# A change to a kernel

A Trainium2 kernel in raw Bass. Each change is traced through the code before it is run; then its result is given, and at the end why.

## The inputs

From the reference program:

~~~python
D_MODEL = 1024
BATCH = 1
SEQ = 512
DEPTH = 1
N_HEADS_A = 8
HEAD_DIM_A = 64
N_IDX_HEADS = 16
IDX_DIM = 64
TOPK_MAX = 256
N_HEADS_B = 8
QK_NOPE_DIM = 64
QK_ROPE_DIM = 32
V_DIM_B = 64
Q_LORA = 384
KV_LORA = 256
D_MIX = N_HEADS_A * HEAD_DIM_A + N_HEADS_B * V_DIM_B
D_FF = 2816
ROPE_THETA = 10000.0
EPS = 1e-6
Q_BLOCK = 128
PROJ_SIZES = (
    N_HEADS_A * HEAD_DIM_A,
    HEAD_DIM_A,
    HEAD_DIM_A,
    N_IDX_HEADS * IDX_DIM,
    IDX_DIM,
    N_IDX_HEADS,
    Q_LORA,
    KV_LORA,
    QK_ROPE_DIM,
)
D_PROJ = sum(PROJ_SIZES)
CTX_LEN = 256
GRID_W = 64
D_CONV = 1024
CONV_W = 3
N_Q_HEADS = 8
N_KV_HEADS = 2
HEAD_DIM = 128
GROUP = N_Q_HEADS // N_KV_HEADS
N_MOD = 9
Q_W = N_Q_HEADS * HEAD_DIM
KV_W = N_KV_HEADS * HEAD_DIM
PIECE_WIDTHS = (D_CONV, D_CONV, D_CONV, Q_W, KV_W, KV_W, 2 * D_MODEL)
D_IN = int(sum(PIECE_WIDTHS))
SPLITS = tuple(int(s) for s in np.cumsum(PIECE_WIDTHS)[:-1])
_drawn_inputs = setup_inputs
def setup_inputs(seed=0):
    out = dict(first_inputs(seed))
    for name, value in second_inputs(seed + 1).items():
        if name != "x":
            out[name + "_2"] = value
    return out
def setup_inputs(seed=0):
    import zlib
    import numpy as np
    out = dict(_drawn_inputs(seed))
    spreads = {}
    factors = {'g_q_lat': 5.279,
     'g_kv_lat': 3.717,
     'ctx_2': 8.0,
     'c_ctx_2': 3.475,
     'b_mod_2': 2.702,
     'norm1_g_2': 3.57,
     'norm3_g_2': 3.589,
     'q_norm_g_2': 8.0,
     'k_norm_g_2': 8.0}
    for name, (base, spread) in spreads.items():
        noise = np.random.default_rng([zlib.crc32(name.encode()), seed]).standard_normal(out[name].shape)
        drawn = base * np.exp(spread * noise) if base else spread * noise
        out[name] = __import__('jax').numpy.asarray(drawn.astype(out[name].dtype))
    for name, factor in factors.items():
        out[name] = (out[name] * factor).astype(out[name].dtype)
    return out
~~~

## The kernel

This version passes the check below. Parts that the changes do not touch are left out, as marked.

~~~python
import concourse.bass as bass
from concourse import mybir
from contextlib import ExitStack
P = 128
F32 = mybir.dt.float32
F32R = mybir.dt.float32r
ACT = mybir.ActivationFunctionType
ALU = mybir.AluOpType
AX = mybir.AxisListType
ds = bass.ds
T, TC, D, DFF = 512, 256, 1024, 2816
KD = D // P
# ... lines 13 to 25 left out
W_IN_TILES = ([("qi", j, 640 + j * P) for j in range(8)] + [("misc", 0, None), ("kv", 0, 512)]
              + [("qa", j, j * P) for j in range(4)] + [("lat", j, 1744 + j * P) for j in range(5)])
MISC = ((1664, 64, 0), (2384, 32, 64), (1728, 16, 96))
assert sum(CHUNKS) * P == DFF
# ... lines 30 to 39 left out
        self.sem, self.n, self.turn = sem, 0, 0
# ... lines 41 to 46 left out
def build(nc, inp, out):
    ctx = ExitStack()
    with ctx:
        def sb(name, shape, dt=F32, st=ctx):
            return st.enter_context(nc.sbuf_tensor(name, shape, dt))
        def sem(name):
            return ctx.enter_context(nc.semaphore(name))
        X = sb("X", [P, KD, T])
        xg = ExitStack()
        XG = sb("XG", [P, KD, T], F32, xg)
        xg.close()
        NH = sb("NH", [P, KD, T + TC], F32R)
        nf = ExitStack()
        NLF = sb("NLF", [P, KD, T + TC], F32, nf)
        nf.close()
        NL = sb("NL", [P, KD, T + TC], F32R)
        rr = ExitStack()
        RAWR = [sb(f"RAWR{s}", [P, SLOT], F32R, rr) for s in range(2)]
        rr.close()
        RAW = [sb(f"RAW{s}", [P, SLOT]) for s in range(2)]
        wf = ExitStack()
        WHF, WLF = [[sb(f"{x}{s}", [P, SLOT], F32, wf) for s in range(2)] for x in ("WHF", "WLF")]
        wf.close()
        WH = [sb(f"WH{s}", [P, SLOT], F32R) for s in range(2)]
        WL = [sb(f"WL{s}", [P, SLOT], F32R) for s in range(2)]
        ident, ones = sb("ident", [P, P]), sb("ones", [P, P])
# ... lines 73 to 78 stand in the diff
        CV2 = sb("CV2", [P, KD, 2])
        MOD = sb("MOD", [P, NMOD * KD, 2])
        NM, DEN = sb("NM", [P, 4]), sb("DEN", [P, 4])
        GS = sb("GS", [P, 5, KD])
        HG = sb("HG", [P, 3, KD])
# ... lines 84 to 86 left out
        ff = ExitStack()
        spare = ExitStack()
        sb("PAD0", [P, 6 * (T + TC)], F32, spare)
        FS = sb("FS", [P, 3, T], F32, spare)
        spare.close()
# ... lines 92 to 94 left out
        late = ExitStack()
        OUTB = sb("OUTB", [P, NT, D], F32, late)
        late.close()
        MW = [sb(f"MW{s}", [P, KD // 2, 2 * P], F32, ff) for s in range(2)]
        CXIN = sb("CXIN", [P, KD, TC], F32, ff)
        ff.close()
        ld = ExitStack()
        XIN = sb("XIN", [P, T // P, D], F32, ld)
        XSQ = sb("XSQ", [P, T // P, D], F32, ld)
        ld.close()
        st = ExitStack()
        QAR = sb("QAR", [P, 4, T], F32R, st)
        KAR, KAL = sb("KAR", [P, T], F32R, st), sb("KAL", [P, T], F32R, st)
        st.close()
        a1 = ExitStack()
# ... lines 110 to 116 left out
        PERM = NLF[:, 0:2, T:T + TC].rearrange("p a (b c) -> p a b c", b=2)
        M8 = sb("M8", [P, 8], F32, a1)
        WI = sb("WI", [P, NT, IDX_HEADS], F32, a1)
        early = ExitStack()
# ... lines 121 to 124 left out
        early.close()
# ... lines 126 to 128 left out
        a1.close()
        a2 = ExitStack()
        M = sb("M", [P, KD, T], F32, a2)
        GA = sb("GA", [P, KD, T], F32, a2)
        conv = ExitStack()
        YH, YL = sb("YH", [P, KD, T], F32R, conv), sb("YL", [P, KD, T], F32R, conv)
        conv.close()
        mix = ExitStack()
        MH, ML = sb("MH", [P, KD, T], F32R, mix), sb("ML", [P, KD, T], F32R, mix)
        mix.close()
# ... lines 139 to 145 left out
        a2.close()
        PS = ctx.enter_context(nc.psum_tensor("PS", [P, 8 * 512], F32))
        B = [PS[:, i * 512:(i + 1) * 512] for i in range(8)]
        G, U, CG, CU = (B[0], B[2]), (B[1], B[3]), (B[4], B[6]), (B[5], B[7])
# ... lines 150 to 161 left out
        x_loaded = [sem(f"x_loaded{t}") for t in range(NT)]
        c_loaded, v_loaded = sem("c_loaded"), sem("v_loaded")
        tp_done, tp_out = sem("tp_done"), sem("tp_out")
        x_sq, x_rms = sem("x_sq"), sem("x_rms")
        first_loaded, first_hi, first_lo = sem("first_loaded"), sem("first_hi"), sem("first_lo")
        norm_lo2 = sem("norm_lo2")
# ... lines 168 to 173 stand in the diff
        ix_hi, ix_split = sem("ix_hi"), sem("ix_split")
        v_zero, v_mm, v_out = sem("v_zero"), sem("v_mm"), sem("v_out")
        pj_rope, pj_y, pj_cos, pj_sw, pj_rot = (sem(f"pj_{c}") for c in ("rope", "y", "cos", "sw", "rot"))
        pj_key, pj_key_out, pj_query, pj_query_out = (sem(f"pj_{c}") for c in ("key", "key_out", "query", "query_out"))
        pe_query, pe_key, b_zero, px16 = [sem(f"pe_query{i}") for i in range(4)], sem("pe_key"), sem("b_zero"), sem("px16")
        at_s, at_m, at_e, at_r, at_t, at_c = (sem(f"at_{c}") for c in "smertc")
# ... lines 180 to 210 left out
        def loaded(b0, u, i=0):
            return i * 32 + 16 * sum(dmas[(b0 + u) % 2:b0 + u + 1:2])
# ... lines 213 to 232 left out
        assert M0["ffn3"] + NF + 8 == 2 * MOD_PAIRS
# ... lines 234 to 261 left out
        def wait(eng, s, value):
            if value is not None:
                eng.wait_ge(s, value)
        VF, SF = VA[:, :, :].rearrange("p a t -> p (a t)"), SA[:, :, :].rearrange("p a t -> p (a t)")
        norms = []
        class Norm:
            def __init__(self, src, n, tok, gain, dst=None, shift=None, ready=None, early=False, rows=False):
                self.src, self.n, self.tok, self.gain, self.dst, self.shift = src, n, tok, gain, dst, shift
                self.ready = ready
                self.base, self.no = sum(m.n for m in norms if m.applied), sum(not m.rows for m in norms)
                self.rows, self.sq = rows, sum(m.n for m in norms if not m.rows)
# ... lines 273 to 275 left out
                self.lo, self.lo2 = sum(m.n - len(m.pooled) for m in norms if m.dst), sum(len(m.pooled) for m in norms)
                self.mm, self.acc = sum(m.sums for m in norms), sum(m.n - 2 for m in norms if m.early)
                self.low = sum(m.n for m in norms if m.dst)
                self.cols = tok // P
                self.dg = sum(m.cols for m in norms)
# ... lines 281 to 294 left out
        def squares(m, k):
# ... lines 296 to 299 left out
            if m.tok < T:
                return SA[:, k % 2, T:T + TC]
            return VA[:, 0, 0:m.tok] if m.early and k == 0 else SA[:, k % 2, 0:m.tok]
        def x_src(k):
            return X[:, k, :]
        def n_dst(k):
            return NH[:, k, 0:T], NL[:, k, 0:T]
        def items_of(n):
            found = []
            for half, t in enumerate(W_IN_TILES[2 * n:2 * n + 2]):
                name, j = t[0], t[1]
                found += {"qi": [("rope", half, VA[:, half, 0:T])] if name == "qi" else None,
                          "qa": [("rope", half, QA[:, j, :])] if name == "qa" else None,
                          "misc": [("twice", half, VA[:, half, 0:T]), ("kr", half, None), ("wi", half, None)],
                          "kv": [("twice", half, KA[:, :]), ("va", half, None)], "lat": []}[name]
            return found
        ITEMS = [items_of(n) for n in range(10)]
# ... lines 317 to 322 stand in the diff
        NG = len(UNITS) // PER_GROUP
        def q_scores(u):
            kind, h, q = UNITS[u]
            keys = (q + 1) * P
            if kind == "b":
                r = slice(0, P if h % 2 else 96)
# ... lines 329 to 334 left out
        def qa_spare(j):
            return NL[64:128, 2 + 2 * (j % 2):4 + 2 * (j % 2), T:T + TC]
# ... lines 337 to 340 left out
        def pt_of(u):
            kind, h, q = UNITS[u]
            i = q if kind == "b" else h // 2
# ... lines 344 to 352 left out
        INDEX = [(1, h) for h in range(IDX_HEADS)] + \
# ... lines 354 to 356 left out
        IX0 = {n: sum(2 * len(IN_W[m]) for m in IN_W if m < n) for n in range(6, 11)}
        N1 = IX0[10]
        IX_BANK = [(6, 7)[i % 2] if i < IX0[8] else (4, 5)[i % 2] if i >= IX0[9] else (6, 7, 4, 5)[(i - IX0[8]) % 4]
                   for i in range(N1)] + [i % 4 for i in range(len(INDEX) - N1)]
        def ix_before(n):
            found = [i for i in range(n) if INDEX[i][0] == INDEX[n][0]]
            return found[-1] + 1 if found else None
# ... lines 364 to 367 left out
        def ix_bank_free(n):
            found = [i for i in range(n) if IX_BANK[i] == IX_BANK[n]]
            return found[-1] + 1 if found else None
# ... lines 371 to 374 left out
        def low_of(j, q0, q1):
            if q0 == 1:
                return NL[:, 2 + j // 2, T + (j % 2) * P:T + (j % 2 + 1) * P]
# ... lines 378 to 389 left out
        def scaled_by(kind, u):
            return len([x for x in range(u + 1) if by_dve(x) == kind])
# ... lines 392 to 399 left out
        def p_slot2(u):
            return (VA, SA)[u % 4 // 2][:, u % 2, :]
# ... lines 402 to 420 left out
        PX16 = PERM[:, 0, 0, :]
# ... lines 422 to 440 left out
        def c_dst(k):
            return NH[:, k, T:T + TC], NL[:, k, T:T + TC]
# ... lines 443 to 457 left out
        def q_full(i):
            return (VA, SA)[i % 2][:, :, T:T + TC]
        def q_low(i):
            return RAWR[(1 - v2_b % 2, v2_b % 2)[i // 4]][:, (i % 4) * T:(i % 4 + 1) * T]
        def k_low(h):
            return NL[:, 3 * h:3 * h + 3, T:T + TC]
        KXB = [(G, U)[h][k_b % 2] for h in range(KVC)]
        KCB = [B[5][:, h * TC:(h + 1) * TC] for h in range(KVC)]
        def q_bank(i):
            return (G, U)[i % 2][(q_b + i // 2) % 2]
# ... lines 468 to 486 left out
        def _(sp):
# ... lines 488 to 508 left out
            def gate_up(b0, n, wg, cg, wu, cu, m0=None):
                for b, j, s, _ in stage(sp, b0, n):
                    wait(sp, w_lo, after(b, -1))
# ... lines 512 to 516 left out
            def pairs(b0, n, w, k0, kn, c0, straight=False, m0=None):
                for b, j, s, _ in stage(sp, b0, n, straight):
                    if b0 == ba_b and j < 2:
                        sp.wait_ge(at2_s, 16 * (j + 1))
                    wait(sp, w_lo, after(b, -1))
# ... lines 522 to 527 left out
            def ffn(stages, wg, cg, wu, cu, wd, last=False, name=None):
                k0, m0 = 0, M0.get(name)
                for c, (kn, (bg, bd)) in enumerate(zip(CHUNKS, stages)):
# ... lines 531 to 538 left out
            for n in range(10):
# ... lines 540 to 543 left out
                for half, (name, j, c) in enumerate(W_IN_TILES[2 * n:2 * n + 2]):
# ... lines 545 to 547 left out
                if n == 1:
# ... lines 549 to 553 left out
                    sp.dma_start(PERM, inp["perms"].rearrange("p (a b) c -> p a b c", a=2)).then_inc(a_loaded, 16)
# ... lines 555 to 625 left out
        def _(pe):
# ... lines 627 to 664 left out
            def norm_spread(m, banks_free):
                wait(pe, psum_free, banks_free)
# ... lines 667 to 675 left out
            def busy(n):
                for _ in range(n):
                    pe.matmul(B[6][:, 0:P], ident[:, :], ones[:, :], start=True, stop=True)
            def begin(b):
# ... lines 680 to 683 left out
                wait(pe, psum_free, after(b, -1))
            def tile(outs, wt, xs, kn, ready=None, m=None, between=None):
                for k in range(kn):
# ... lines 687 to 689 left out
                    if m is not None:
                        (o,), ((xh, xl),) = outs, xs
                        pe.wait_ge(norm_hi, m.low + k + 1)
# ... lines 693 to 705 left out
            def tiles(outs, wt, xs, kn, ready=None, m=None, within=None, halves=None, between=None):
# ... lines 707 to 709 left out
                for i, k in enumerate(ks):
# ... lines 711 to 716 left out
                    if m is not None:
                        pe.wait_ge(norm_hi, m.low + k + 1)
                    elif ready is not None:
                        pe.wait_ge(ready[0], ready[1] + k + 1)
                    w = [wt(half, k) for half in range(2)]
                    for x, (xh, xl) in enumerate(xs):
# ... lines 723 to 728 left out
                    for x, (xh, xl) in enumerate(xs):
# ... lines 730 to 737 left out
            def gate_up(b0, n, xs, banks, ready, xu=None, ready_u=None, m=None):
                for b, j, s, _ in stage(pe, b0, n, m is norm_x1):
# ... lines 740 to 746 left out
                    else:
# ... lines 748 to 751 left out
                        elif m is not None and isinstance(j, int) and j:
# ... lines 753 to 782 left out
            def pairs(b0, n, xs, banks, kn, ready=None, straight=False, also=None, halves=None, between=None):
                for b, j, s, _ in stage(pe, b0, n, straight):
# ... lines 785 to 803 left out
            xb = [[[G[s][:, :]] for s in range(2)], [[U[s][:, :]] for s in range(2)]]
            xcb = [[[G[s][:, :], CG[s][:, 0:TC]] for s in range(2)], [[U[s][:, :], CU[s][:, 0:TC]] for s in range(2)]]
            XS = [part(NH, NL, 0, T)]
            XCS = XS + [part(NH, NL, T, T + TC)]
            HS = [part(HH, HL, 0, T)]
            HCS = HS + [part(HH, HL, T, T + TC)]
            def ffn(stages, m, h0, xs, hs, banks, last=False):
                for c, (kn, (bg, bd)) in enumerate(zip(CHUNKS, stages)):
# ... lines 812 to 825 left out
            def items(n, i0=0, i1=None):
                for i, (kind, half, _) in list(enumerate(ITEMS[n], ITEM0[n]))[i0:i1]:
                    y = COPY0[n] + COPIED[n].index(half)
                    src = SA[:, y % 2, 0:T]
                    pe.wait_ge(rope_y, y + 1)
                    if i >= 2:
                        pe.wait_ge(rope_out, i - 1)
                    o = B[4 + i % 2]
# ... lines 834 to 843 stand in the diff
                s = v_b % 2
                if t == 0:
                    begin(v_b)
                    pe.wait_ge(norm_lo, norm_kv.lo + 2)
                if t >= 2:
                    pe.wait_ge(v_out, t - 1)
                for k in range(2):
                    xh, xl = (z[:, (3, 7)[k], t * P:(t + 1) * P] for z in (NH, NL))
# ... lines 852 to 856 left out
            def index_pair(n):
                if n == 0:
                    pe.wait_ge(ix_split, 17)
                    pe.wait_ge(rope_out, ITEM0[5])
                if n == IX0[8] + 2:
                    pe.wait_ge(rope_out, ITEM0[10])
                if n == N1:
                    pe.wait_ge(psum_free, v_b)
                for i in (n, n + 1):
                    wait(pe, ix_relu, ix_bank_free(i))
# ... lines 867 to 875 left out
            for n in range(10):
# ... lines 877 to 891 left out
                    c = (half * KD + k) * P
                    return WH[s][:, c:c + P], WL[s][:, c:c + P]
                if n == 0:
                    last = tiles(((G[s][:, :],), (U[s][:, :],)), wt, XS, KD, m=norm_mix)
                for half in range(len(W_IN_TILES[2 * n:2 * n + 2])) if n else ():
                    last = tile(((G, U)[half][s][:, :],), lambda k: wt(half, k), XS, KD, between=index_between(half))
                    if half == 0:
                        if n == 1:
                            pe.wait_ge(a_loaded, 16 * A_LOADS)
                        if len(W_IN_TILES[2 * n:2 * n + 2]) == 2:
                            items(n - 1, 0, 2)
                last.then_inc(pe_done, 1)
            def three(o, wh, wl, xh, xl, first, final):
                pe.matmul(o, wh, xh, start=first, stop=False)
                pe.matmul(o, wh, xl, start=False, stop=False)
                return pe.matmul(o, wl, xh, start=False, stop=final)
            def rope_product(n):
                s = (pj_b + n) % 2
# ... lines 910 to 912 left out
                for k in range(3):
                    c = k * 384 + 256
                    wh, wl = (z[s][:, c:c + P] for z in (WH, WL))
                    last = three(B[6][:, :], wh, wl, NH[:, k, 0:T], NL[:, k, 0:T], k == 0, k == 2)
                last.then_inc(pj_rope, 1)
            def key_product(n, p):
# ... lines 919 to 921 left out
                elif n:
                    pe.wait_ge(pj_key_out, 2)
                elif p:
                    pe.wait_ge(ix_relu, len(INDEX))
                o = key_bank(n, p)
                for k in range(2):
                    c = 1152 + k * 256 + p * P
                    last = three(o[:, :], WH[s][:, c:c + P], WL[s][:, c:c + P],
                                 NH[:, (3, 7)[k], 0:T], NL[:, (3, 7)[k], 0:T], k == 0, k == 1)
                last.then_inc(pj_key, 1)
            def query_product(n, p):
# ... lines 933 to 935 left out
                elif n:
                    pe.wait_ge(pj_query_out, 4 * n - 2)
                for k in range(3):
                    c = k * 384 + p * P
                    wh, wl = (z[s][:, c:c + P] for z in (WH, WL))
                    last = three(B[5 + p][:, :], wh, wl, NH[:, k, 0:T], NL[:, k, 0:T], k == 0, k == 2)
# ... lines 942 to 975 left out
            def turn(u):
# ... lines 977 to 982 left out
                elif u == 1:
# ... lines 984 to 988 left out
            def wo_early(i0, i1):
# ... lines 990 to 992 left out
                elif i0 == 18:
                    pe.wait_ge(at_o, 4)
                s = wo_b % 2
                for i in range(i0, i1):
                    k, x, half = KD // 2 + i // 6, i // 2 % 3, i % 2
                    c = (k * 2 + half) * P
                    pe.matmul(wo_bank[half], (WL if x == 1 else WH)[s][:, c:c + P], (NL if x == 2 else NH)[:, k, 0:T],
                              start=i < 2, stop=False)
            def values_step(j, t):
                g, x = divmod(j, 2)
                if t == 0:
# ... lines 1004 to 1006 left out
                    elif x == 0 and g == 1:
                        pe.wait_ge(pj_rot, 2)
                    elif x == 0:
# ... lines 1010 to 1021 left out
            for n in range(N1, len(INDEX), 2):
                if n == N1 + 2:
                    norm_sums(norm_kv, None, 1)
                elif n == N1 + 4:
# ... lines 1026 to 1031 left out
                elif n == SWAP_AT:
# ... lines 1033 to 1040 left out
            for u in range(-AHEAD, len(UNITS)):
# ... lines 1042 to 1045 left out
                elif u + AHEAD == 10:
                    rope_product(1)
                    key_product(1, 0)
                elif u + AHEAD == 11:
                    query_product(1, 0)
                elif u + AHEAD == 12:
                    rope_swap(1)
                elif u + AHEAD == 14:
                    key_product(1, 1)
                elif u + AHEAD == 15:
                    query_product(1, 1)
                elif u + AHEAD == 16:
# ... lines 1058 to 1067 left out
            def wo_last(k, c0, c1):
                s = wo_b % 2
                for x in range(3):
                    for half in range(2):
                        c = (k * 2 + half) * P
                        last = pe.matmul(wo_bank[half][:, c0:c1], (WL if x == 1 else WH)[s][:, c:c + P],
                                         (NL if x == 2 else NH)[:, k, c0:c1], start=False, stop=k == KD // 2 - 1 and x == 2)
# ... lines 1075 to 1090 left out
            fold(MOD_EARLY, 16 * BOTH, M0["ffn3"], G[1 - ffn3[0][0] % 2])
# ... lines 1092 to 1106 left out
            def key_sums():
                for i in range(2 * KVC):
# ... lines 1109 to 1114 left out
                    pe.matmul(o, ones[:, :], SA[:, h, at], start=True, stop=True).then_inc(hk_mm, 1)
# ... lines 1116 to 1120 left out
            def head_sums(n):
                for i in (2 * n, 2 * n + 1):
                    pe.wait_ge(hn_sq, i + 1)
                    for t in range(NT):
                        last = pe.matmul(B[4][:, i * NT + t:i * NT + t + 1], SA[:, i % 2, t * P:(t + 1) * P],
# ... lines 1126 to 1136 left out
            for n in range(HC // 2 + 1):
# ... lines 1138 to 1140 left out
                for half in range(2):
# ... lines 1142 to 1146 left out
                    else:
                        last = tile([(G, U)[half][s]], wt, XS, KD)
# ... lines 1149 to 1151 left out
                        elif half == 0:
# ... lines 1153 to 1155 left out
            def scores2(u):
# ... lines 1157 to 1163 left out
                elif u == 0:
# ... lines 1165 to 1174 left out
            def values2(t):
# ... lines 1176 to 1179 left out
                for k in range(KD):
                    xh, xl = (z[:, k, c:c + P] for z in (NH, NL))
# ... lines 1182 to 1188 left out
            for t in range(TK // P):
# ... lines 1190 to 1193 left out
                elif t == 5:
# ... lines 1195 to 1235 left out
        def _(act):
            def split(s, at, b):
                act.wait_ge(w_loaded[1 - s], at)
                wait(act, pe_done, after(b, 0))
                act.activation(WH[1 - s][:, :], RAW[1 - s][:, :], ACT.Copy).then_inc(w_hi, 1)
# ... lines 1241 to 1263 left out
            def norm_high(m, k0=0, k1=None):
                if m.dst:
                    for k in range(k0, k1 or m.n):
# ... lines 1267 to 1272 left out
                        else:
                            ins = act.activation(m.dst(k)[0], scaled(m, k), ACT.Copy)
# ... lines 1275 to 1280 left out
            def ctx_work(j):
# ... lines 1282 to 1286 left out
                elif j == 1:
# ... lines 1288 to 1290 left out
                if 0 < j < 3:
                    for n in (2 * j - 2, 2 * j - 1):
                        act.wait_ge(ctx_tp, n + 1)
                        act.activation(CX[:, (n % 2) * 4:(n % 2) * 4 + 4, (n // 2) * P:(n // 2 + 1) * P],
                                       B[6 + n % 2][:, :].rearrange("p (f c) -> p f c", f=4), ACT.Copy).then_inc(ctx_out, 1)
            def gate_up(b0, n, tok, func=ACT.Silu, ahead=False, high=None):
                for b, j, s, at in stage(act, b0, n, high is not None, lead=2 if ahead else 0):
                    if not (ahead and isinstance(j, int) and j == 0):
                        split(s, at, b)
                    if high is not None:
                        norm_high(high, j, j + 1)
                    act.wait_ge(pe_done, b + 1)
                    wait(act, psum_free, after(b, -1))
                    if tok > T:
                        act.activation(SA[:, s, T:tok], CG[s][:, 0:tok - T], func)
                    act.activation(SA[:, s, 0:T], G[s][:, :], func).then_inc(gate_done, 1)
# ... lines 1307 to 1330 left out
            def out_copied(k):
                act.wait_ge(ot_done, k + 1)
                act.activation(OUTB[:, :, k * P:(k + 1) * P], B[4 + k % 3][:, :].rearrange("p (t c) -> p t c", t=NT),
                               ACT.Copy).then_inc(ot_out, 1)
            def ffn(stages, tok, m, ahead=True):
                for c, (kn, (bg, bd)) in enumerate(zip(CHUNKS, stages)):
                    ctx = m is norm_x1
                    gate_up(bg, kn, tok, ahead=ahead and c == 0, high=norm_c1 if ctx and c == 1 else None)
# ... lines 1339 to 1349 left out
            for h in range(2):
                act.wait_ge((first_loaded, w_loaded[0])[h], 16)
                ins = act.activation(WH[0][:, h * D:(h + 1) * D], RAW[0][:, h * D:(h + 1) * D], ACT.Copy)
# ... lines 1353 to 1355 left out
            for v, name in enumerate(("c", "c_ctx")):
# ... lines 1357 to 1360 left out
            def index_relu(n):
                act.wait_ge(ix_mm, n + 1)
                wait(act, ix_acc, ix_slot_free(n))
                keys = (INDEX[n][0] + 1) * P
                act.activation(ix_relu_slot(n)[:, 0:keys], B[IX_BANK[n]][:, 0:keys], ACT.Relu).then_inc(ix_relu, 1)
            for n in range(10):
# ... lines 1367 to 1369 left out
                if n == 8:
                    act.activation(warm[:, :], eps[:, :], ACT.Sqrt)
                    act.wait_ge(rope_out, ITEM0[10])
                    norm_squares(norm_q, 0, 2)
                elif n == 9:
                    norm_squares(norm_q, 2, 3)
                for i in range(IX0.get(n, 0), IX0.get(n + 1, 0) if n in IN_W else 0):
                    index_relu(i)
                for i, half in enumerate(COPIED[n], COPY0[n]):
                    if i == COPY0[n]:
                        act.wait_ge(pe_done, b + 1)
# ... lines 1381 to 1387 stand in the diff
            norm_squares(norm_kv, 1, 2)
            norm_high(norm_q, 0, 2)
            norm_root(norm_kv)
            norm_high(norm_q, 2, 3)
            def rope_copied(n):
# ... lines 1393 to 1395 left out
                act.activation(rope_y_of(n), B[6][:, :], ACT.Copy).then_inc(pj_y, 1)
            for n in range(N1, len(INDEX)):
# ... lines 1398 to 1401 left out
                for t in range(NT):
                    if n == VALUES_AT[t]:
# ... lines 1404 to 1408 left out
                        act.activation(o[:, :, 0, 0:64], v[:, :, 0, :], ACT.Copy)
                        act.activation(o[:, :, 1, 64:128], v[:, :, 1, :], ACT.Copy).then_inc(v_out, 1)
# ... lines 1411 to 1413 left out
            def queries_copied(n, p):
                act.wait_ge(pj_query, 2 * n + p + 1)
                for i in (2 * p, 2 * p + 1):
                    if n:
                        act.wait_ge(at_s, 4 * i + 4)
                    act.activation(QB[half_rows(i), i, :], B[5 + p][half_rows(i), :], ACT.Copy).then_inc(pj_query_out, 1)
# ... lines 1420 to 1427 left out
            def normalised(u):
# ... lines 1429 to 1431 left out
                act.activation(p, p, ACT.Copy, scale=stat(DEN, u)).then_inc(at_r, 1)
            def turned(u):
# ... lines 1434 to 1438 left out
                act.activation(pt_of(u), B[2 + u % 2][:, 0:keys].rearrange("p (s q) -> p s q", q=P), ACT.Copy)\
                    .then_inc(at_c, 1)
            def heads(g):
# ... lines 1442 to 1444 left out
                act.activation(o, i, ACT.Copy).then_inc(at_h, 1)
# ... lines 1446 to 1449 left out
            for u in range(-AHEAD, len(UNITS)):
# ... lines 1451 to 1460 left out
                elif u + AHEAD == 12:
                    queries_copied(1, 0)
                elif u + AHEAD == 17:
                    queries_copied(1, 1)
                elif u in WO_SPLIT:
# ... lines 1466 to 1468 left out
                    act.activation(WH[wo_b % 2][:, i * T:(i + 1) * T], RAW[wo_b % 2][:, i * T:(i + 1) * T], ACT.Copy)\
# ... lines 1470 to 1477 left out
            act.activation(RB[:, :], B[4][:, :], ACT.Copy).then_inc(f_rb, 1)
            ffn(ffn3, T + TC, norm_x2)
            norm(norm_x2, conv_b)
            gate_up(conv_b, KD, T, func=ACT.Copy, ahead=True)
            for b, j, s, at in stage(act, bg_b, KD // 2, True):
# ... lines 1483 to 1487 left out
                elif j == 1:
                    norm_root(norm_c2)
                elif j == 2:
                    norm_high(norm_c2)
            gate_up(gc_b, KD, T, func=ACT.Sigmoid)
            for b, j, s, at in stage(act, ga_b, KD // 2):
                split(s, at, b)
                act.wait_ge(pe_done, b + 1)
                for half in range(2):
                    o = GA[:, ds(j * 2 + half, 1), :].rearrange("p a t -> p (a t)")
                    last = act.activation(o, (G, U)[half][s][:, :], ACT.Sigmoid)
# ... lines 1499 to 1501 left out
            for h in range(KVC):
                act.activation(SA[:, h, 0:T], KXB[h], ACT.Square).then_inc(hk_sq, 1)
            for h in range(KVC):
                act.activation(SA[:, h, T:T + TC], KCB[h], ACT.Square).then_inc(hk_sq, 1)
            def q_high(i):
                act.wait_ge(hn_out, i + 1)
                act.activation(two(QT[:, i, :]), q_full(i), ACT.Copy).then_inc(hn_hi, 1)
            for b in range(q_b, v2_b):
# ... lines 1510 to 1513 left out
                if b == q_b:
                    for i, n in enumerate((1, 2, 4)):
# ... lines 1516 to 1519 left out
                for i in (2 * (b - q_b), 2 * (b - q_b) + 1):
                    if i >= 2:
                        act.wait_ge(hn_mm, i - 1)
                    act.activation(SA[:, i % 2, 0:T], q_bank(i), ACT.Square).then_inc(hn_sq, 1)
            def k_high(h):
                act.wait_ge(hk_out, h + 1)
                act.activation(KT[:, h, :], KTF[:, h, :], ACT.Copy).then_inc(hk_hi, 1)
# ... lines 1527 to 1541 left out
            def turned2(u):
                n = u // 4
                for x in range(2):
# ... lines 1545 to 1547 left out
                    act.activation(pt2_of(n, x, u % 4),
                                   B[4 + x][:, 0:3 * P].rearrange("p (t q) -> p t q", q=P),
                                   ACT.Copy).then_inc(at2_c, 1)
            def heads2(n):
                act.wait_ge(at2_v, n + 1)
                g, q = n // NT, n % NT
                act.activation(NH[:, g * 4:g * 4 + 4, q * P:(q + 1) * P],
                               o_bank(n)[:, :].rearrange("p (h q) -> p h q", h=4), ACT.Copy).then_inc(at2_h, 1)
            for u in range(1 - AHEAD, len(UNITS2)):
# ... lines 1557 to 1560 left out
                if SPLIT_AT <= u < SPLIT_AT + 8 and (u - SPLIT_AT) % 2 == 0:
# ... lines 1562 to 1564 left out
                    act.activation(WH[s][:, at], RAW[s][:, at], ACT.Copy).then_inc(w_hi if i == 3 else w_part, 1)
# ... lines 1566 to 1581 left out
            act.activation(OUTB[:, 1, :], OUTB[:, 1, :], ACT.Copy, scale=RT[:, 1:2]).then_inc(out_ready[1], 1)
        @block.vector
        def _(dve):
            own = Count(dve_s)
            def split(s, b):
                dve.wait_ge(w_hi, b + 2)
                dve.tensor_tensor(WL[1 - s][:, :], RAW[1 - s][:, :], WH[1 - s][:, :].bitcast(F32),
                                  ALU.subtract).then_inc(w_lo, 1)
# ... lines 1590 to 1606 left out
            def norm_low(m, k):
                if k in m.pooled:
                    return
                dve.wait_ge(norm_hi, m.low + k + 1)
                h, l = m.dst(k)
                if m.shift:
                    ins = dve.scalar_tensor_tensor(out=l, in0=scaled(m, k), scalar=m.shift(k),
                                                   in1=h.bitcast(F32), op0=ALU.add, op1=ALU.subtract)
                else:
                    ins = dve.tensor_tensor(l, scaled(m, k), h.bitcast(F32), ALU.subtract)
# ... lines 1617 to 1627 left out
            def mods(b0, j, s, m0):
# ... lines 1629 to 1632 left out
                if t == 0:
                    wait(dve, mod_z, None if isinstance(j, int) and j + m0 == 0 else j + m0)
# ... lines 1635 to 1657 left out
            def folded(p0, p1, nv):
                o = {0: B[5], KD: G[1 - ffn3[0][0] % 2], BOTH: B[4]}[p0]
# ... lines 1660 to 1666 left out
            def early_mods():
# ... lines 1668 to 1672 left out
                for n, (name, i, v) in enumerate(MODULATED[0:2]):
# ... lines 1674 to 1678 left out
            def ctx_work(j):
                if j == 0:
                    early_mods()
                elif j == 2:
# ... lines 1683 to 1694 left out
            def mods_finished(t0, t1, scales, halves):
                c = VEC["b_mod"][0]
                for v, n in enumerate((t1, NCTX)):
# ... lines 1698 to 1706 left out
            def gate_up(b0, n, tok, g0, h0, m0=None, low=None):
                for b, j, s, at in stage(dve, b0, n, low is not None, lead=2 if b0 in (ffn3[0][0], ffn2[0][0]) else 0):
                    if low is not None:
                        if j == 0:
                            dve.wait_ge(mod_z, M0["ffn3"])
                        norm_scaled(low, j)
# ... lines 1713 to 1718 left out
                    if low is not None:
                        norm_low(low, j)
# ... lines 1721 to 1724 left out
                    wait(dve, h_split, after(j + h0, -1))
                    if tok > T:
                        dve.tensor_tensor(VA[:, s, T:tok], SA[:, s, T:tok], CU[s][:, 0:tok - T], ALU.mult)
                    dve.tensor_tensor(VA[:, s, 0:T], SA[:, s, 0:T], U[s][:, :], ALU.mult).then_inc(psum_free, 1)
                    mods_out(b0, j, s, m0)
            def down(b0, tok, by, by_ctx, straight=False, m0=None, also=None):
                for b, j, s, at in stage(dve, b0, KD // 2, straight):
# ... lines 1732 to 1740 left out
                    for half, bank in enumerate((G, U)):
# ... lines 1742 to 1769 left out
            def ffn(stages, tok, name, by, by_ctx=None, last=False):
                g0, h0, m0 = G0[name], H0[name], M0.get(name)
                for c, (kn, (bg, bd)) in enumerate(zip(CHUNKS, stages)):
# ... lines 1773 to 1792 left out
            dve.tensor_tensor(WL[0][:, 0:D], RAW[0][:, 0:D], WH[0][:, 0:D].bitcast(F32), ALU.subtract).then_inc(first_lo, 1)
# ... lines 1794 to 1808 left out
            def index_sum(n):
# ... lines 1810 to 1813 left out
                wait(dve, ix_acc, ix_before(n))
# ... lines 1815 to 1832 left out
            def selected(n):
                for _ in range(n):
                    next(selection, None)
            for n in range(10):
                b = w_in_b + n
                s = b % 2
                if n == 0:
                    split(s, b)
                    dve.wait_ge(a_loaded, 16 * A_LOADS)
                    own.settle(dve, dve.memset(VAP[:, :, :, :], 0.0))
                for i in range(IX0.get(n, 0), IX0.get(n + 1, 0) if n in IN_W else 0):
                    index_sum(i)
                    if n >= 8:
                        selected(1)
                if n == 9:
                    norm_inverse(norm_q)
                    selected(4)
# ... lines 1850 to 1857 stand in the diff
                        own.settle(dve, dve.tensor_tensor(VA[:, half, 0:T], y[:, :], TA[:, 0, :], ALU.mult))
                    if kind == "kr":
                        own.settle(dve, dve.tensor_tensor(KPE[64:96, :], y[64:96, :], TB[64:96, 0, :], ALU.mult))
                for half, t in enumerate(W_IN_TILES[2 * n:2 * n + 2]):
# ... lines 1862 to 1867 stand in the diff
                if n >= 8:
                    selected(3 if n == 8 else 2)
                for i, (kind, half, dst) in enumerate(ITEMS[n], ITEM0[n]):
                    dve.wait_ge(rope_mm, i + 1)
                    o = B[4 + i % 2]
                    if kind in ("wi", "va"):
                        turned = o[:, :].rearrange("p (t c) -> p t c", c=P)
                    if kind == "wi":
                        ins = dve.tensor_scalar(WI[:, :, :], turned[:, :, 96:96 + IDX_HEADS],
                                                float(IDX_HEADS * 64) ** -0.5, None, ALU.mult)
                    elif kind == "va":
                        dve.tensor_copy(VAP[:, :, 0, 0:64], turned[:, :, 64:128])
                        ins = dve.tensor_copy(VAP[:, :, 1, 64:128], turned[:, :, 64:128])
                    else:
                        r, tab = (slice(64, 96), TB) if kind == "kr" else (slice(0, P), TA)
                        if kind == "twice":
                            own.settle(dve, dve.tensor_tensor(VA[:, half, 0:T], B[6 + i % 2][:, :], TA[:, 0, :], ALU.mult))
                        own.settle(dve, dve.tensor_tensor(RB[r, :], o[r, :], tab[r, 1, :], ALU.mult))
                        a, d = (KPE[r, :], KPE[r, :]) if kind == "kr" else (VA[r, half, 0:T], dst)
# ... lines 1887 to 1911 left out
            for n in range(N1 + 2, len(INDEX)):
                if n == SPLIT_PJ:
                    split(v_b % 2, v_b)
                elif n == ROPE_AT + 2:
                    rope_cos(0)
                elif n == SWAP_AT + 2:
# ... lines 1918 to 1932 left out
            def split_part(b, i):
                s, at = b % 2, slice(i * T, (i + 1) * T)
                last = dve.tensor_tensor(WL[s][:, at], RAW[s][:, at], WH[s][:, at].bitcast(F32), ALU.subtract)
                if i == 3:
                    last.then_inc(w_lo, 1)
            def masked(u):
                kind, h, q = UNITS[u]
# ... lines 1940 to 1943 left out
                elif u == 1:
                    for i in range(4):
                        dve.wait_ge(pe_query[i], 16)
                bias = CM[:, (NT - 1 - q) * P:T] if kind == "b" or q == 0 else BIAS[:, q - 1, 0:keys]
                scale = float(96 if kind == "b" else 64) ** -0.5
# ... lines 1949 to 1959 left out
            def heads(g):
                dve.wait_ge(at_h, g + 1)
                i = value_bank(g)[:, :] if g < 4 else value_bank(g)[:, :].rearrange("p (h q) -> p h q", h=4)
                dve.tensor_tensor(heads_out(g, NL), i, heads_out(g, NH).bitcast(F32), ALU.subtract).then_inc(at_o, 1)
            ROUNDS = TOPK // 8
            assert all(32 + HA * q - AHEAD > ROUNDS * q for q in range(1, NT))
# ... lines 1966 to 1968 left out
            for u in range(-AHEAD, len(UNITS)):
                if 0 <= u + 1 < len(UNITS):
                    inverse(u + 1)
                if u + AHEAD == len(UNITS) - HA:
                    for _ in selection:
# ... lines 1974 to 1988 left out
                elif u + AHEAD == 11:
                    rope_cos(1)
                    keys_copied(1, 0)
                elif u + AHEAD == 12:
                    rope_sum(1)
                elif u + AHEAD == 16:
                    keys_copied(1, 1)
                elif u - 1 in WO_SPLIT:
# ... lines 1997 to 2008 left out
            for b, j, s, at in stage(dve, conv_b, KD):
# ... lines 2010 to 2012 left out
                dve.tensor_tensor(VA[:, s, 1:T + 1], SA[:, s, 0:T], U[s][:, :], ALU.mult).then_inc(psum_free, 1)
# ... lines 2014 to 2028 left out
            for b, j, s, at in stage(dve, bg_b, KD // 2, True):
# ... lines 2030 to 2032 left out
                elif j == 2:
# ... lines 2034 to 2037 left out
                for half in range(2):
                    last = dve.tensor_tensor(VA[:, half, 0:T], (G, U)[half][s][:, :], M[:, 2 * j + half, :], ALU.mult)
                last.then_inc(psum_free, 1)
            dve.wait_ge(psum_free, gc_b)
            for b, j, s, at in stage(dve, gc_b, KD):
# ... lines 2043 to 2045 left out
                dve.tensor_tensor(M[:, ds(j, 1), :].rearrange("p a t -> p (a t)"), SA[:, s, 0:T], U[s][:, :],
# ... lines 2047 to 2125 left out
            def heads2(n):
                dve.wait_ge(at2_h, n + 1)
                g, q = n // NT, n % NT
                h, l = (z[:, g * 4:g * 4 + 4, q * P:(q + 1) * P] for z in (NH, NL))
                dve.tensor_tensor(l, o_bank(n)[:, :].rearrange("p (h q) -> p h q", h=4), h.bitcast(F32), ALU.subtract)\
                    .then_inc(at2_o, 1)
            for u in range(len(UNITS2)):
                normalised2(u)
                if SPLIT_AT < u <= SPLIT_AT + 8 and (u - SPLIT_AT) % 2 == 1:
# ... lines 2135 to 2137 left out
                    ins = dve.tensor_tensor(WL[s][:, at], RAW[s][:, at], WH[s][:, at].bitcast(F32), ALU.subtract)
# ... lines 2139 to 2146 left out
            for b, j, s, at in stage(dve, ba_b, KD // 2, True):
# ... lines 2148 to 2151 left out
                for half in range(2):
                    own.inc(dve.tensor_tensor(VA[:, half, 0:T], (G, U)[half][s][:, :], GA[:, 2 * j + half, :], ALU.mult))
# ... lines 2154 to 2168 left out
        def _(pool):
            def hidden(b0, n, tok, g0):
                for b, j, s, _ in stage(pool, b0, n):
# ... lines 2172 to 2176 left out
                    pool.tensor_tensor(l, VA[:, s, 0:tok], h.bitcast(F32), ALU.subtract).then_inc(h_split, 1)
# ... lines 2178 to 2181 left out
            def branch(b0, h_to, l_to, y0):
                for b, j, s, _ in stage(pool, b0, KD // 2, True):
# ... lines 2184 to 2203 left out
            def lows(m):
                for k in m.pooled:
                    pool.wait_ge(norm_hi, m.low + k + 1)
                    h, l = m.dst(k)
                    pool.tensor_tensor(l, scaled(m, k), h.bitcast(F32), ALU.subtract).then_inc(norm_lo2, 1)
# ... lines 2209 to 2216 left out
            for i in range(9):
                n, half = divmod(i, 2)
                pool.wait_ge(rope_out, ITEM0[n] + half + 1)
# ... lines 2220 to 2228 left out
                else:
                    pool.tensor_tensor(KIL[:, :], y, hi.bitcast(F32), ALU.subtract).then_inc(ix_split, 1)
# ... lines 2231 to 2233 left out
            pool.wait_ge(rope_out, ITEM0[10])
# ... lines 2235 to 2240 left out
            for j in range(4):
                pool.tensor_copy(qa_high(j), two_halves(QA[:, j, :])).then_inc(qa_hi, 1)
                pool.wait_ge(qa_hi, j + 1)
                pool.tensor_tensor(two_halves(QAR[:, j, :]), two_halves(QA[:, j, :]), qa_high(j).bitcast(F32),
                                   ALU.subtract).then_inc(qa_lo, 1)
            high = NL[:, 6:8, T:T + TC]
            pool.tensor_copy(high[0:64], two_halves(KA[0:64, :])).then_inc(ka_hi, 1)
# ... lines 2248 to 2288 left out
def _constants():
    import numpy as np
    f32 = np.float32
    def rope(dim):
# ... lines 2293 to 2339 left out
~~~

## The check

Each version is built for the chip and then run in the instruction-level simulator with its race detector on. The run must end, and the outputs must be finite and agree with the reference within bounds. A version can fail by a data race, a semaphore race, a deadlock, NaN or inf, wrong values, a read of memory that it has not written, or a refusal by the build. The simulator fills memory that was never written with NaN and refuses most reads of bytes that still belong to an earlier tile.

## Change 1, to the kernel above

~~~diff
--- before.py
+++ after.py
@@ -73,6 +73,9 @@
         vecs = sb("vecs", [P, NVEC])
         eps, warm = sb("eps", [P, 1]), sb("warm", [P, 1])
         Z, FOLD = sb("Z", [P, ZCOLS]), sb("FOLD", [P, P])
+        sr = ExitStack()
+        SAR, VAR = sb("SAR", [P, 2, T + TC], F32R, sr), sb("VAR", [P, 2, T + TC], F32R, sr)
+        sr.close()
         SA = sb("SA", [P, 2, T + TC])
         VA = sb("VA", [P, 2, T + TC])
         RB = sb("RB", [P, T])
@@ -168,6 +171,7 @@
         out_r = sem("out_r")
         xg_done, ot_done, ot_out, out_ready = sem("xg_done"), sem("ot_done"), sem("ot_out"), [sem(f"out_ready{t}") for t in range(NT)]
         rope_y, rope_mm, rope_out = sem("rope_y"), sem("rope_mm"), sem("rope_out")
+        rope_low = sem("rope_low")
         lat_out = sem("lat_out")
         a_loaded = sem("a_loaded")
         ix_mm, ix_relu, ix_acc = sem("ix_mm"), sem("ix_relu"), sem("ix_acc")
@@ -317,6 +321,9 @@
         ITEM0 = [sum(len(x) for x in ITEMS[:n]) for n in range(11)]
         COPIED = [[h for h, t in enumerate(W_IN_TILES[2 * n:2 * n + 2]) if t[0] != "lat"] for n in range(10)]
         COPY0 = [sum(len(x) for x in COPIED[:n]) for n in range(11)]
+        ROPES = [x[0] == "rope" for found in ITEMS for x in found]
+        def rope_parts(i, half):
+            return SAR[:, half, 0:T], (SAR, VAR)[half][:, :, T:T + TC]
         UNITS = [("b", h, q) for h in range(HB) for q in range(NT)] + \
             [("a", h, q) for q in range(NT) for h in (*range(0, HA, 2), *range(1, HA, 2))]
         PER_GROUP = 8
@@ -834,10 +841,17 @@
                     if kind in ("wi", "va"):
                         for t in range(NT):
                             last = pe.transpose(o[:, t * P:(t + 1) * P], src[:, t * P:(t + 1) * P], ident[:, :])
+                    elif kind == "rope":
+                        assert y % 2 == half
+                        pe.wait_ge(rope_low, sum(ROPES[:i + 1]))
+                        high, low = rope_parts(i, half)
+                        pe.matmul(o[:, :], NL[:, 0, T:T + P], high, start=True, stop=False)
+                        last = pe.matmul(o[:, :].rearrange("p (a t) -> p a t", a=2), NL[:, 0, T:T + P], low,
+                                         start=False, stop=True)
                     else:
                         if kind == "twice":
                             pe.matmul(B[6 + i % 2][:, :], PERM[:, 0, 1, :], src, start=True, stop=True)
-                        p = {"rope": 0, "twice": 2, "kr": 3}[kind]
+                        p = {"twice": 2, "kr": 3}[kind]
                         last = pe.matmul(o[:, :], PERM[:, p // 2, p % 2, :], src, start=True, stop=True)
                     last.then_inc(rope_mm, 1)
             def values(t):
@@ -1381,7 +1395,8 @@
                     if i >= 2:
                         done = [ITEM0[m] + len([x for x in ITEMS[m] if x[1] <= h]) for m in range(10) for h in COPIED[m]]
                         act.wait_ge(rope_mm, done[i - 2])
-                    act.activation(SA[:, i % 2, 0:T], (G, U)[half][b % 2][:, :], ACT.Copy).then_inc(rope_y, 1)
+                    to = SAR if W_IN_TILES[2 * n + half][0] in ("qi", "qa") else SA
+                    act.activation(to[:, i % 2, 0:T], (G, U)[half][b % 2][:, :], ACT.Copy).then_inc(rope_y, 1)
                 if n == 9:
                     norm_root(norm_q)
                     norm_squares(norm_kv, 0, 1)
@@ -1850,8 +1865,13 @@
                 dve.wait_ge(pe_done, b + 1)
                 for i, half in enumerate(COPIED[n], COPY0[n]):
                     dve.wait_ge(rope_y, i + 1)
-                for kind, half, _ in ITEMS[n]:
+                for i, (kind, half, _) in enumerate(ITEMS[n], ITEM0[n]):
                     y = (G, U)[half][s]
+                    if kind == "rope":
+                        high, low = rope_parts(i, half)
+                        dve.tensor_tensor(low, y[:, :].rearrange("p (a t) -> p a t", a=2),
+                                          high.bitcast(F32).rearrange("p (a t) -> p a t", a=2), ALU.subtract)\
+                            .then_inc(rope_low, 1)
                     if kind in ("rope", "twice"):
                         wait(dve, ix_split, split_of(n - 1, half) if n else None)
                     if kind == "rope":
@@ -1862,6 +1882,7 @@
                     if t[0] == "lat":
                         own.settle(dve, dve.tensor_copy(CQ[:, t[1], :], (G, U)[half][s][:, :]))
                         dve.sem_inc(lat_out, 1)
+                wait(dve, rope_low, sum(ROPES[:ITEM0[n + 1]]) or None)
                 dve.sem_inc(psum_free, 1)
                 if n < 9:
                     split(1 - s, b + 1)
~~~

### Trace

1. The hunks in order.
- Allocation: SAR and VAR, [128, 2, 768] F32R, are opened in `sr` and closed just before SA and VA, so they alias those two.
- New semaphore `rope_low`.
- `ROPES` flags rope items. `rope_parts` gives high = SAR[:, half, 0:512] and low = (SAR, VAR)[half][:, :, 512:768].
- PE `items`: the rope kind waits on `rope_low`, then runs two accumulating matmuls into B[4 + i%2] with stationary NL[:, 0, 512:640].
- ACT: the copy of G/U goes to SAR for qi and qa tiles, to SA otherwise.
- DVE: a new subtract writes `low` and increments `rope_low`.
- DVE: a wait on `rope_low` is placed before `psum_free`.

2. Indices. W_IN_TILES has 8 qi tiles (n=0..3), misc and kv (n=4), qa (n=5,6), and lat (n=7,8, and a single tile at 9). ITEMS sizes are 2,2,2,2,5,2,2,0,0,0. ITEM0 = 0,2,4,6,8,13,15,17,17,17,17 and COPY0 = 0,2,4,6,8,10,12,14. For every rope item y = COPY0[n] + half with COPY0 even, so `assert y % 2 == half` holds. ROPES is true for i=0..7 and i=13..16, 12 in all.

3. `rope_low` counts. PE waits: i=0 needs 1, i=7 needs 8, i=13 needs 9, i=16 needs 12. DVE increments in the same item order. DVE's closing wait needs 2, 4, 6, 8, 8 (n=4), 10, 12, then 12 for the rest. Each is met by DVE's own earlier increments. A single engine increments the semaphore, so each value names one instruction.

4. Can a cycle form? The new subtract for batch n sits after `pe_done` ≥ b+1 and `rope_y`, and ahead of that item's own `ix_split` wait. PE runs `items(n - 1, 0, 2)` after half 0 of batch n, which is after `pe_done` of batch n-1. For half 1, the subtract follows half 0's `ix_split` wait on pool work of batch n-1. That work needs `rope_out` of batch n-1, and so needs `rope_mm` from the items PE ran earlier. Nothing waits on a later PE step, and no cycle appears.

5. Alias and space. Both SAR and VAR are released before SA and VA are allocated with equal sizes. SAR lands on SA's bytes and VAR on VA's, and the space total is unchanged.

6. Order of high (SAR[:, half, 0:512]).
- ACT writes it after `rope_mm` ≥ done[i-2], which covers the PE read of the earlier item.
- The earlier DVE read of high precedes that PE item through `rope_low`, so it is covered transitively.
- DVE reads after `rope_y` ≥ i+1, and PE also waits on `rope_y` ≥ y+1.
- At n=5, slot 0 was last read by PE through SA for n=4, where done[8] = 11 covers twice, kr and wi. That closes it.

7. Order of low.
- Half 0 writes SAR[:, 0:2, 512:768], half 1 writes VAR[:, 0:2, 512:768]. These columns are disjoint from `VA[:, half, 0:T]` and from high.
- The previous reader is the PE matmul of batch n-1 (for n=5, of batch 3). DVE already waited `rope_mm` ≥ i+1 for every item of batch n-1 in its closing loop, before starting batch n.
- Batch 0: the earlier users of these columns are the norms' scaled values and the modulation's flipped tiles, both in VA. Their ordering lines are left out. The first FFN's context width cannot be settled from the printed lines.
- After n=6, `norm_squares(norm_q, ...)` waits `rope_out` ≥ 17, which follows the last PE read.

8. PSUM. The new DVE read of G/U comes after the `rope_y` waits for both halves, so ACT has finished with those banks. The `rope_low` wait completes the read before `psum_free`. The two matmuls form one group: start, then accumulate over all 512 columns. The second one views the bank as [128, 2, 256], matching low's [128, 2, 256]. The moving row step is 768 elements inside one partition row of 1536, so the partition-step rule is kept.

9. The new stationary operand. `PERM = NLF[:, 0:2, T:T + TC]` viewed as p a b c, so `PERM[:, 0, 0, :]` is NLF[:, 0, 512:640]. NLF is closed just before NL is allocated with the same shape, so NL[:, 0, 512:640] is the same bytes and the same matrix as the old p=0. Ordering is held by `pe.wait_ge(a_loaded, 16 * A_LOADS)` at n=1, ahead of the first `items` call.

10. Who writes those bytes, and under which name? The writer is `sp.dma_start(PERM, inp["perms"]...)`, a float32 DMA under the name NLF. The read now comes under the name NL as F32R. Two questions follow.
- Ownership: does the simulator count those bytes as belonging to NLF when NL reads them? The kernel has the same pairing elsewhere. RAWR/RAW, WHF/WH and XG are aliases used under both names, and `q_low` returns RAWR views of bytes that DMAs fill as RAW. In those printed cases the write and the read may share a name, so they do not settle a cross-name read. NLF is the earlier allocation and its write is the latest one to these bytes. No printed line rewrites NL[:, 0, 512:640] under NL before the rope matmul. `low_of` uses rows from 2 upward, `c_dst` belongs to the second layer's context norms, and `qa_spare` uses rows 2 and up.
- Dtype: the DMA Bandwidth & Descriptors page of the Trainium skill says a float32r destination always means a cast, so float32r is produced by conversion. Here an F32R matmul consumes bytes that a plain float32 DMA wrote. The values are 0 and ±1 at most, so the numbers are exact. Whether the build rejects this, the Trainium skill does not say.

11. Other cross-name reads. `src = SA[:, y % 2, 0:T]` is no longer read for rope items, because PE and DVE both use SAR. At n=4 ACT writes under SA and PE reads under SA. Later SA and VA users write before they read, as far as printed. The closing sum reads `VA[r, half, 0:T]`, which is written under VA. Every new read except the stationary has a writer under the same name.

12. Values. high is y rounded to F32R by ACT's copy. low = y − high, with the a=2 split mapping columns 0..255 and 256..511 the same way on DVE and on PE. The sum P·high + P·low rebuilds P·y. The cosine term still reads y from PSUM. Values are preserved.

13. Weighing. Counts, order and values close, and no race or cycle was found. The one access without a same-name writer is the stationary NL[:, 0, 512:640], filled only through NLF by DMA. It is met on every schedule at the first rope matmul, item 0. The check refuses most reads of bytes that still belong to another tile, and the kernel is careful elsewhere to keep F and R aliases so that writer and reader share a name. A build refusal over an unrounded F32R operand would come earlier, but the Trainium skill states no rule for it. The forecast is a refused read of bytes held under NLF, with a pass and a build refusal as the alternatives.

Verdict before the run: it reads memory that it has not written, or goes out of bounds (chance of passing: 33 in 100).

### Result

The version read memory that it had not written, or went out of bounds.

~~~text
RuntimeError: Attempt to read data for sbuf tensor NL (id: 10) accessed memory that's potentially conflicting with
  - NLF (line 51, 
~~~

## Why change 1 failed

Another version passed the same check. Against the failing version:

~~~diff
--- before.py
+++ after.py
@@ -171,7 +171,7 @@
         out_r = sem("out_r")
         xg_done, ot_done, ot_out, out_ready = sem("xg_done"), sem("ot_done"), sem("ot_out"), [sem(f"out_ready{t}") for t in range(NT)]
         rope_y, rope_mm, rope_out = sem("rope_y"), sem("rope_mm"), sem("rope_out")
-        rope_low = sem("rope_low")
+        rope_low, perm_r = sem("rope_low"), sem("perm_r")
         lat_out = sem("lat_out")
         a_loaded = sem("a_loaded")
         ix_mm, ix_relu, ix_acc = sem("ix_mm"), sem("ix_relu"), sem("ix_acc")
@@ -322,6 +322,7 @@
         COPIED = [[h for h, t in enumerate(W_IN_TILES[2 * n:2 * n + 2]) if t[0] != "lat"] for n in range(10)]
         COPY0 = [sum(len(x) for x in COPIED[:n]) for n in range(11)]
         ROPES = [x[0] == "rope" for found in ITEMS for x in found]
+        PERMR = NL[:, 6, T:T + P]
         def rope_parts(i, half):
             return SAR[:, half, 0:T], (SAR, VAR)[half][:, :, T:T + TC]
         UNITS = [("b", h, q) for h in range(HB) for q in range(NT)] + \
@@ -845,8 +846,8 @@
                         assert y % 2 == half
                         pe.wait_ge(rope_low, sum(ROPES[:i + 1]))
                         high, low = rope_parts(i, half)
-                        pe.matmul(o[:, :], NL[:, 0, T:T + P], high, start=True, stop=False)
-                        last = pe.matmul(o[:, :].rearrange("p (a t) -> p a t", a=2), NL[:, 0, T:T + P], low,
+                        pe.matmul(o[:, :], PERMR, high, start=True, stop=False)
+                        last = pe.matmul(o[:, :].rearrange("p (a t) -> p a t", a=2), PERMR, low,
                                          start=False, stop=True)
                     else:
                         if kind == "twice":
@@ -912,6 +913,7 @@
                     if half == 0:
                         if n == 1:
                             pe.wait_ge(a_loaded, 16 * A_LOADS)
+                            pe.wait_ge(perm_r, 1)
                         if len(W_IN_TILES[2 * n:2 * n + 2]) == 2:
                             items(n - 1, 0, 2)
                 last.then_inc(pe_done, 1)
@@ -1854,6 +1856,7 @@
                 if n == 0:
                     split(s, b)
                     dve.wait_ge(a_loaded, 16 * A_LOADS)
+                    dve.tensor_copy(PERMR, PERM[:, 0, 0, :]).then_inc(perm_r, 1)
                     own.settle(dve, dve.memset(VAP[:, :, :, :], 0.0))
                 for i in range(IX0.get(n, 0), IX0.get(n + 1, 0) if n in IN_W else 0):
                     index_sum(i)
~~~

The new rope matmuls take `NL[:, 0, T:T + P]` as stationary operand. Those bytes are filled by `sp.dma_start(PERM, inp["perms"]...)`, with `PERM = NLF[:, 0:2, T:T + TC]`. NLF is closed just before NL is allocated with the same shape, so both names cover the same bytes, last written as NLF. The rule comes from the check and the message: a read under NL of bytes still held by NLF is refused. The message names the two tensors, not the instruction; it is likely the first rope matmul, item 0, issued at n == 1. The old code read `PERM[:, p // 2, p % 2, :]`, under the name that wrote it.

The repair defines `PERMR = NL[:, 6, T:T + P]`, fills it by `dve.tensor_copy(PERMR, PERM[:, 0, 0, :])` after `a_loaded`, orders PE behind it with `pe.wait_ge(perm_r, 1)`, and uses PERMR in both matmuls. This cures the cause, since NL now has its own writer, and the copy produces a float32r operand.

By the code, the bytes were loaded and ordered by `a_loaded`, so the ownership objection is the checker's; whether a chip handles float32 bytes read as float32r without conversion was not run.

The trace in hindsight. Step 10 decided it: writer under NLF, reader under NL. Step 10's "The values are 0 and ±1" was a guess, since the perms constants are left out. Its claim that nothing rewrites NL[:, 0, 512:640] first covers printed lines only; the message confirms it. The result settles ownership and shows that the build accepted the DMA-written F32R operand. Steps 4 and 7 rested on left-out lines (`split_of`, batch 0's earlier users of columns 512:768); the repaired version keeps those accesses and passed the simulator.

To carry over. When a change reads an aliased SBUF buffer under a different tensor name (here NL in place of NLF), find the last write to those bytes and confirm it was made under the reading name. If not, write the bytes under the reading name or read them under the writing one; or, as here, copy them into the reading tensor, with a semaphore before the first read.
